# A change to a kernel

A Trainium2 kernel in Tile for eight cores. Each change is traced through the code before it is run; then its result is given, and at the end why.

## The inputs

From the reference program:

~~~python
D_MODEL = 1024
BATCH = 1
SEQ = 1024
DEPTH = 1
MEM_LEN = 256
MIX_WIDTH = D_MODEL
GDN_HEADS = 4
GDN_HEAD_DIM = 128
GDN_WIDTH = GDN_HEADS * GDN_HEAD_DIM
CFM_WIDTH = MIX_WIDTH - GDN_WIDTH
GDN_SHORT_CONV = 4
CHUNK = 64
CFM_KERNEL = 31
XATTN_HEADS = 4
XATTN_HEAD_DIM = D_MODEL // XATTN_HEADS
D_FF = 2816
FFN_CONV = 3
EPS = 1e-6
IN_COLS = 4 * GDN_WIDTH + 2 * GDN_HEADS + 2 * CFM_WIDTH
kernel_name = "hybrid_gdn_conformer_xattn_convffn"
_drawn_inputs = setup_float32
def setup_float32(seed: int = 0) -> dict:
    key = jax.random.key(0)
    ks = jax.random.split(key, 24)
    f32 = jnp.float32
    def nrm(k, shape, scale):
        return jax.random.normal(k, shape, f32) * scale
    x = nrm(ks[0], (BATCH, SEQ, D_MODEL), 1.0)
    mem = nrm(ks[1], (BATCH, MEM_LEN, D_MODEL), 1.0)
    norm_g = 1.0 + nrm(ks[2], (DEPTH, 6, D_MODEL), 0.05)
    w_in = nrm(ks[3], (DEPTH, D_MODEL, IN_COLS), D_MODEL ** -0.5)
    gdn_conv_w = nrm(ks[4], (DEPTH, GDN_SHORT_CONV, 3 * GDN_WIDTH), GDN_SHORT_CONV ** -0.5)
    gdn_a_log = jnp.log(jax.random.uniform(ks[5], (DEPTH, GDN_HEADS), f32, 1.0, 16.0))
    dt = jnp.exp(jax.random.uniform(ks[6], (DEPTH, GDN_HEADS), f32,
                                    math.log(1e-3), math.log(1e-1)))
    gdn_dt_bias = dt + jnp.log(-jnp.expm1(-dt))
    gdn_norm_g = 1.0 + nrm(ks[7], (DEPTH, GDN_HEAD_DIM), 0.05)
    cfm_dw_w = nrm(ks[8], (DEPTH, CFM_KERNEL, CFM_WIDTH), CFM_KERNEL ** -0.5)
    cfm_dw_b = nrm(ks[9], (DEPTH, CFM_WIDTH), 0.02)
    cfm_ln_g = 1.0 + nrm(ks[10], (DEPTH, CFM_WIDTH), 0.05)
    cfm_ln_b = nrm(ks[11], (DEPTH, CFM_WIDTH), 0.02)
    w_out = nrm(ks[12], (DEPTH, MIX_WIDTH, D_MODEL), MIX_WIDTH ** -0.5)
    mem_norm_g = 1.0 + nrm(ks[13], (DEPTH, D_MODEL), 0.05)
    xa_w_q = nrm(ks[14], (DEPTH, D_MODEL, D_MODEL), D_MODEL ** -0.5)
    xa_w_kv = nrm(ks[15], (DEPTH, D_MODEL, 2 * D_MODEL), D_MODEL ** -0.5)
    xa_w_o = nrm(ks[16], (DEPTH, D_MODEL, D_MODEL), D_MODEL ** -0.5)
    ffn_w_up = nrm(ks[17], (DEPTH, D_MODEL, 2 * D_FF), D_MODEL ** -0.5)
    ffn_conv_w = nrm(ks[18], (DEPTH, FFN_CONV, 2 * D_FF), FFN_CONV ** -0.5)
    ffn_conv_b = nrm(ks[19], (DEPTH, 2 * D_FF), 0.02)
    ffn_w_down = nrm(ks[20], (DEPTH, D_FF, D_MODEL), D_FF ** -0.5)
    return {"x": x, "mem": mem, "norm_g": norm_g, "w_in": w_in, "gdn_conv_w": gdn_conv_w,
            "gdn_a_log": gdn_a_log, "gdn_dt_bias": gdn_dt_bias, "gdn_norm_g": gdn_norm_g,
            "cfm_dw_w": cfm_dw_w, "cfm_dw_b": cfm_dw_b, "cfm_ln_g": cfm_ln_g, "cfm_ln_b": cfm_ln_b,
            "w_out": w_out, "mem_norm_g": mem_norm_g, "xa_w_q": xa_w_q, "xa_w_kv": xa_w_kv,
            "xa_w_o": xa_w_o, "ffn_w_up": ffn_w_up, "ffn_conv_w": ffn_conv_w,
            "ffn_conv_b": ffn_conv_b, "ffn_w_down": ffn_w_down}
def setup_float32(seed=0):
    import zlib
    import numpy as np
    out = dict(_drawn_inputs(seed))
    spreads = {}
    factors = {'cfm_ln_b': 4.841, 'ffn_conv_b': 4.067}
    for name, (base, spread) in spreads.items():
        noise = np.random.default_rng([zlib.crc32(name.encode()), seed]).standard_normal(out[name].shape)
        drawn = base * np.exp(spread * noise) if base else spread * noise
        out[name] = __import__('jax').numpy.asarray(drawn.astype(out[name].dtype))
    for name, factor in factors.items():
        out[name] = (out[name] * factor).astype(out[name].dtype)
    return out
def setup_inputs():
    return {k: jnp.asarray(v).astype(jnp.bfloat16) for k, v in setup_float32(0).items()}
~~~

## The kernel

This version passes the check below. Parts that the changes do not touch are left out, as marked.

~~~python
import ml_dtypes
import numpy as np
import concourse.bass as bass
from concourse import mybir
from concourse.libnrt import PhysicalAddress, get_dma_mask_from_physical, logical_to_physical_core_id
AF = mybir.ActivationFunctionType
ALU = mybir.AluOpType
AX = mybir.AxisListType
BF = mybir.dt.bfloat16
F32 = mybir.dt.float32
G8 = [list(range(8))]
EPS = 1e-6
# ... lines 13 to 35 left out
def kernel(tc, ins, outs):
# ... lines 37 to 39 left out
    ng = ins["norm_g"][0]
    w_in = ins["w_in"][0].rearrange("(k p) c -> p k c", p=128)
    out = outs[0][0]
    pid_s = nc.sync.partition_id()
    hd_s = nc.sync.snap(pid_s % 4)
    hf_s = nc.sync.snap(pid_s // 4)
    pid_v = nc.vector.partition_id()
    hd_v = nc.vector.snap(pid_v % 4)
    hf_v = nc.vector.snap(pid_v // 4)
    prev_v = nc.vector.snap((pid_v + 7) % 8)
    V, S, P, T = nc.vector, nc.scalar, nc.gpsimd, nc.tensor
    D = nc.sync.dma_start
    DA = nc.scalar.dma_start
    import contextlib
    es = contextlib.ExitStack()
    with es:
        cst = es.enter_context(tc.sbuf_pool(name="cst", bufs=1))
        mid = es.enter_context(tc.sbuf_pool(name="mid", bufs=1))
        wp = es.enter_context(tc.sbuf_pool(name="wp", bufs=1))
        pP = es.enter_context(tc.psum_pool(name="pP", bufs=2))
        pC = es.enter_context(tc.psum_pool(name="pC", bufs=2))
        pN = es.enter_context(tc.psum_pool(name="pN", bufs=1))
        pS = es.enter_context(tc.psum_pool(name="pS", bufs=1))
        pF = es.enter_context(tc.psum_pool(name="pF", bufs=2))
        def mkps(pool, tag):
            def f(dt=F32):
                n = (512 if dt == F32 else 1024)
                return pool.tile([128, n], dt, name="ps" + tag, tag=tag)
            return f
        psP, psC, psN, psS, psF = mkps(pP, "P"), mkps(pC, "C"), mkps(pN, "N"), mkps(pS, "S"), mkps(pF, "F")
        s_send = mid.tile([128, 128], BF, name="s_send")
# ... lines 71 to 87 stand in the diff
        cbd = nc.inline_tensor(_const_bf(), name="cbd")
        cfd = nc.inline_tensor(_const_f32(), name="cfd")
        cmd = nc.inline_tensor(_const_core(), name="cmd")
# ... lines 91 to 111 stand in the diff
        w_kv = ep.tile([128, 8, 256], BF, name="w_kv")
        dt_b = ep.tile([128, 8], BF, name="dt_b")
        wa_v = w_in[:, :, 0:2048].rearrange("p k (b c) -> p k b c", b=4)
        wa_t = w_a[:].rearrange("p k (b c) -> p k b c", b=4)
        def load_wa(k0, k1, b0, b1):
            for b in range(b0, b1):
                D(out=wa_t[:, k0:k1, b, :], in_=wa_v[:, k0:k1, b, bass.ds(hd_s * 128, 128)])
        warm = cst.tile([128, 1], F32, name="warm")
        V.memset(warm[:], 1.0)
# ... lines 121 to 127 stand in the diff
        DA(out=rowsg[:], in_=ng[0].rearrange("(a p) -> a p", p=128))
        DA(out=w_ab[:], in_=w_in[:, :, 2048:2056])
        D(out=xt[1][:], in_=x[bass.ds(hf_s * 512 + 128, 128), :])
        src = ins["gdn_conv_w"][0].rearrange("t (b c) -> t b c", b=3)
        for t in range(3):
            D(out=rows2[4 * t:4 * t + 4, :], in_=src[:, t, bass.ds(hd_s * 128, 128)])
        for n in range(2, 4):
            D(out=xt[n][:], in_=x[bass.ds(hf_s * 512 + 128 * n, 128), :])
        load_wa(0, 8, 1, 2)
        D(out=dt_b[:, 0:4], in_=ins["gdn_a_log"][0:1, :].to_broadcast([128, 4]))
        D(out=dt_b[:, 4:8], in_=ins["gdn_dt_bias"][0:1, :].to_broadcast([128, 4]))
        load_wa(0, 8, 0, 1)
# ... lines 140 to 156 stand in the diff
        D(out=w_kv[:, :, 0:128], in_=wkv[:, :, bass.ds(pid_s * 128, 128)])
        D(out=w_kv[:, :, 128:256], in_=wkv[:, :, bass.ds(pid_s * 128 + 1024, 128)])
        xres = mid.tile([128, 1024], BF, name="xres", tag="xres")
        g1b = mid.tile([128, 1024], BF, name="g1b")
        g3b = mid.tile([128, 1024], BF, name="g3b")
        g5b = mid.tile([128, 1024], BF, name="g5b")
        fcw = ins["ffn_conv_w"][0].rearrange("t (b p) -> (t b) p", p=128)
        wo_v = ins["w_out"][0].rearrange("(k p) c -> p k c", p=128)
        wq_v = ins["xa_w_q"][0].rearrange("(k p) c -> p k c", p=128)
        wxo_v = ins["xa_w_o"][0].rearrange("(k p) c -> p k c", p=128)
        for kk in (2, 3, 0, 1):
            D(out=w_out[:, 2 * kk:2 * kk + 2, :], in_=wo_v[:, 2 * kk:2 * kk + 2, :])
        D(out=xres[:], in_=x[bass.ds(pid_s * 128, 128), :])
        D(out=g1b[:], in_=ng[1:2, :].to_broadcast([128, 1024]))
        for kk in range(4):
            D(out=w_q[:, 2 * kk:2 * kk + 2, :], in_=wq_v[:, 2 * kk:2 * kk + 2, :])
        D(out=g3b[:], in_=ng[3:4, :].to_broadcast([128, 1024]))
        D(out=g5b[:], in_=ng[5:6, :].to_broadcast([128, 1024]))
        D(out=rows3[:], in_=fcw[0:88, :])
        D(out=rows4[0:44, :], in_=fcw[88:132, :])
        D(out=rows4[44:88, :], in_=ins["ffn_conv_b"][0].rearrange("(a p) -> a p", p=128))
        ones_b = cst.tile([128, 128], BF, name="ones_b")
        P.memset(ones_b[:], 1.0)
        ones_f = cst.tile([128, 128], F32, name="ones_f")
        P.memset(ones_f[:], 1.0)
        mhalf = cst.tile([128, 8], F32, name="mhalf")
        P.memset(mhalf[:], -0.5)
        ebase = cst.tile([128, 8], F32, name="ebase")
        P.memset(ebase[:], float(np.exp(1.0)))
        cnt = [0]
        last_pow = [None]
        def rstd(ss, n, inv, pool, parts=128, eps=EPS):
            cnt[0] += 1
            t = pool.tile([128, n], F32, name=f"rs{cnt[0]}")
            V.tensor_scalar(t[:parts], ss, inv, eps, ALU.mult, ALU.add)
            r = pool.tile([128, n], F32, name=f"rr{cnt[0]}")
            last_pow[0] = P.tensor_tensor(r[:parts], t[:parts], mhalf[:parts, 0:n], ALU.pow)
            return r
        def prstd(ss, pool, parts=128):
            cnt[0] += 1
            r = pool.tile([128, 1], F32, name=f"rp{cnt[0]}")
            V.tensor_scalar_add(r[:parts], ss, EPS)
            r2 = pool.tile([128, 1], F32, name=f"rq{cnt[0]}")
            P.tensor_tensor(r2[:parts], r[:parts], mhalf[:parts, 0:1], ALU.pow)
            return r2
        def to_cols(rows, nrow, name, pool, psn):
            p = psn(BF)
            n = nrow
            T.transpose(p[:, 0:nrow], rows[0:nrow, :], cb[0:nrow, 0:nrow])
            t = pool.tile([128, n], F32, name=name)
            V.tensor_copy(t[:], p[:, 0:nrow])
            return t
        def keep_warm(after, n):
            p = psN()
            with tc.issue_after(after.ins):
# ... lines 212 to 258 stand in the diff
        x_T(0)
        x_T(1)
        r_rows(0)
        phl = psN()
        for k in range(8):
            T.matmul(phl[:, 32 * k:32 * k + 32], xh[:, k * 128:(k + 1) * 128], drh[:], start=True, stop=True)
        V.tensor_tensor(xT[:, :, 0:32], phl[:, 0:256].rearrange("p (k t) -> p k t", k=8), g0[:, :, None].to_broadcast([128, 8, 32]), ALU.mult)
# ... lines 266 to 276 stand in the diff
            lo, w = (29, 259) if hh == 0 else (288, 256)
            p = psF()
# ... lines 279 to 291 stand in the diff
                return
            sq = ep.tile([128, 256], BF, name="sq", tag="sq", bufs=2)
            V.tensor_mul(sq[:], dst, dst)
            pn = l2ps()
            for n in range(2):
                T.matmul(pn[:, n:n + 1], sq[:, n * 128:(n + 1) * 128], ones_b[:, 0:1], start=True, stop=True)
            r = rstd(pn[:, 0:2], 2, 1.0, ep)
            dr = ep.tile([128, 2, 128], BF, name="dr", tag="dr", bufs=2)
# ... lines 300 to 305 stand in the diff
        for n in range(4):
            for k in range(8):
                T.matmul(pabv[:, n, :], xT[:, k, 32 + 128 * n:160 + 128 * n], w_ab[:, k, :], start=(k == 0), stop=(k == 7))
        zab = ep.tile([128, 4, 8], F32, name="zab")
        V.tensor_tensor(zab[:], pabv, r4[:, :, None].to_broadcast([128, 4, 8]), ALU.mult)
        zz = ep.tile([128, 2, 4], F32, name="zz")
        V.tensor_scalar(zz[:, 0], zab[:, :, bass.ds(hd_v, 1)].rearrange("p n o -> p (n o)"),
                        dt_b[:, bass.ds(hd_v + 4, 1)], None, ALU.add)
        V.tensor_copy(zz[:, 1], zab[:, :, bass.ds(hd_v + 4, 1)].rearrange("p n o -> p (n o)"))
# ... lines 315 to 333 stand in the diff
        V.scalar_tensor_tensor(lnb[:], zz[:, 1], 0.0, ll[:, 1], ALU.min, ALU.subtract)
        V.tensor_scalar(gneg[:], gneg[:], na[:, bass.ds(hd_v, 1)], -1.0, ALU.mult, ALU.mult)
        pgc = psS()
        T.matmul(pgc[:, 0:4], Uf, gneg[:], start=True, stop=True)
        T.matmul(pgc[:, 4:8], ones_f[:], gneg[:], start=True, stop=True)
        gcl = ep.tile([128, 2, 4], F32, name="gcl")
        V.tensor_copy(gcl[:], pgc[:, 0:8].rearrange("p (a n) -> p a n", a=2))
        vx = ep.tile([128, 5, 4], F32, name="vx")
        ngc = ep.tile([128, 4], F32, name="ngc")
        V.tensor_scalar_mul(ngc[:], gcl[:, 0], -1.0)
        V.tensor_add(vx[:, 0], gcl[:, 0], lnb[:])
        V.tensor_sub(vx[:, 1], gcl[:, 1], gcl[:, 0])
        V.tensor_copy(vx[:, 2], lnb[:])
        V.tensor_copy(vx[:, 3], gcl[:, 1])
        V.tensor_scalar_add(vx[:, 4], gcl[:, 0], float(np.log(128.0 ** -0.5)))
        fx = ep.tile([128, 5, 4], F32, name="fx")
        S.activation(fx[:], vx[:], AF.Exp)
        def expmat(rowv, name):
            dg = ep.tile([128, 4, 128], F32, name="dg" + name, tag="dg", bufs=1)
            diag(dg[:], rowv, 4, 128)
            pe = psS()
            pev = pe[:].rearrange("p (n t) -> p n t", n=4)
            T.matmul(pe[:], ident, cb[:, None, 128:256].to_broadcast([128, 4, 128]), start=True, stop=False)
            T.matmul(pe[:], ones_f[:], dg[:].rearrange("p n t -> p (n t)"), start=False, stop=True)
            e = ep.tile([128, 4, 128], BF, name="e" + name)
            for n in range(4):
                S.activation(e[:, n, :], pev[:, n, :], AF.Exp, bias=ngc[:, n:n + 1])
            return e
# ... lines 362 to 377 stand in the diff
        qf = ep.tile([128, 4, 128], BF, name="qf")
        AT = ep.tile([128, 4, 128], BF, name="AT")
        wu = ep.tile([128, 4, 256], BF, name="wu")
        def msk(lv):
            return cb[:, None, 256 + lv * 128:384 + lv * 128].to_broadcast([128, 2, 128])
        idb2 = cb[:, None, 0:128].to_broadcast([128, 2, 128])
# ... lines 384 to 387 left out
        def l_part(hh):
            sl = slice(2 * hh, 2 * hh + 2)
            pk = (psP, psC)[hh]()
# ... lines 391 to 393 left out
            V.tensor_tensor(LT[:], v2(pk), e1[:, sl, :], ALU.mult)
            nm = ep.tile([128, 2, 128], BF, name="Nm", tag=f"Nm{hh}", bufs=2)
            V.tensor_tensor(nm[:], LT[:], msk(0), ALU.mult)
            V.tensor_tensor(nm[:], nm[:], idb2, ALU.add)
            for lv in range(1, 7):
                BT[hh][lv] = ep.tile([128, 2, 128], BF, name=f"BT{hh}{lv}", tag=f"BT{hh}", bufs=5)
                V.tensor_tensor(BT[hh][lv][:], LT[:], msk(lv), ALU.mult)
            pm = (psP, psC)[hh](BF)
            mm = ep.tile([128, 2, 128], BF, name="Mm", tag=f"Mm{hh}", bufs=2)
            for n in range(2):
# ... lines 404 to 424 stand in the diff
            for hh in range(2):
                px = (psP, psC)[hh]()
                for n in range(2):
                    T.matmul(px[:, n * 128:(n + 1) * 128], BT[hh][lv][:, n, :], Mm[hh][:, n, :], start=True, stop=True)
                X[hh] = ep.tile([128, 2, 128], BF, name="X", tag=f"X{hh}", bufs=2)
                S.mul(X[hh][:], v2(px), -1.0)
            for hh in range(2):
                pn = (psP, psC)[hh]()
# ... lines 433 to 438 left out
                N2 = ep.tile([128, 2, 128], BF, name="Nm", tag=f"Nm{hh}", bufs=2)
                if not last:
                    M2 = ep.tile([128, 2, 128], BF, name="Mm", tag=f"Mm{hh}", bufs=2)
                    mv = pn[:, 256:512].rearrange("p (n t) -> p n t", n=2)
                    evac(hh, M2[:], mv)
# ... lines 444 to 449 stand in the diff
            p = psN(BF)
            for n in range(4):
                T.transpose(p[:, n * 128:(n + 1) * 128], src[:, n, :], ident)
            return p[:, 0:512].rearrange("p (n t) -> p n t", n=4)
        pkt = tok(kT)
        V.tensor_tensor(KV[:, :, 0:128], pkt, fb(0), ALU.mult)
        V.tensor_tensor(kd[:], pkt, fb(1), ALU.mult)
        V.tensor_tensor(KV[:, :, 128:256], tok(vT), fb(2), ALU.mult)
        V.tensor_tensor(qf[:], tok(qT), fb(4), ALU.mult)
        for hh in range(2):
            pq = psN()
            for n in range(2):
                T.matmul(pq[:, n * 128:(n + 1) * 128], kT[:, 2 * hh + n, :], qT[:, 2 * hh + n, :], start=True, stop=True)
            V.tensor_tensor(AT[:, 2 * hh:2 * hh + 2, :], v2(pq), e2[:, 2 * hh:2 * hh + 2, :], ALU.mult)
        PT = ep.tile([128, 4, 128], BF, name="PT")
        for hh in range(2):
            pw = (psP, psC)[hh]()
# ... lines 467 to 469 left out
            S.mul(wu[:, 2 * hh:2 * hh + 2, 0:128], pwv[:, :, 0:128], -1.0)
            V.tensor_copy(wu[:, 2 * hh:2 * hh + 2, 128:256], pwv[:, :, 128:256])
            pp = psN()
            ppv = v2(pp)
            for n in range(2 * hh, 2 * hh + 2):
                T.matmul(ppv[:, n - 2 * hh, :], wu[:, n, 0:128], kd[:, n, :], start=True, stop=True)
                V.scalar_tensor_tensor(PT[:, n, :], ident, fx[:, 3, n:n + 1], ppv[:, n - 2 * hh, :], ALU.mult, ALU.add)
        SG = [None] * 5
        for n in range(4):
            pc = psS()
# ... lines 480 to 482 left out
            if n < 3:
                SG[n + 1] = ep.tile([128, 256], BF, name=f"SG{n + 1}")
                V.tensor_copy(SG[n + 1][:, 0:128], pc[:, 0:128])
                T.matmul(pc[:, 128:256], PT[:, n, :], SG[n][:, 128:256] if n > 0 else ident, start=True, stop=True)
                S.copy(SG[n + 1][:, 128:256], pc[:, 128:256])
            else:
# ... lines 489 to 494 stand in the diff
            T.matmul(pqtv[:, n, :], qf[:, n, :], ident, start=True, stop=False)
            T.matmul(pqtv[:, n, :], wu[:, n, 0:128], AT[:, n, :], start=False, stop=True)
        QT = ep.tile([128, 4, 128], BF, name="QT")
        S.copy(QT[:], pqtv)
        pqg = psP()
# ... lines 500 to 502 left out
        QG = ep.tile([128, 4, 128], BF, name="QG")
        S.copy(QG[:, 1:4, :], pqgv[:, 1:4, :])
        zg = ep.tile([128, 4, 128], BF, name="zg")
        rh4 = ep.tile([128, 4], F32, name="rh4")
        V.tensor_scalar_mul(rh4[:], r4[:], 0.5)
        for n in range(4):
            pgt = psF()
            for k in range(8):
                T.matmul(pgt[:, 0:128], xT[:, k, 32 + 128 * n:160 + 128 * n], w_a[:, k, 384:512], start=(k == 0), stop=(k == 7))
            tg = ep.tile([128, 128], BF, name="tg", tag="tg", bufs=4)
            S.activation(tg[:], pgt[:, 0:128], AF.Tanh, scale=rh4[:, n:n + 1])
            zr = ep.tile([128, 128], BF, name="zr", tag="zr", bufs=4)
            S.activation(zr[:], pgt[:, 0:128], AF.Copy, scale=r4[:, n:n + 1])
# ... lines 516 to 522 stand in the diff
            drm.append(dr)
        mT = ep.tile([128, 8, 256], BF, name="mT", tag="xt2")
        for m in range(2):
            for hv in range(2):
                p = psC()
                pv = p[:].rearrange("p (k t) -> p k t", k=4)
                for k in range(4):
                    T.matmul(pv[:, k, :], memt[m][:, (4 * hv + k) * 128:(4 * hv + k + 1) * 128], drm[m][:], start=True, stop=True)
# ... lines 531 to 557 stand in the diff
        for n in range(4):
            pon = po[n // 2][:, (n % 2) * 128:(n % 2 + 1) * 128]
            T.matmul(pon, AT[:, n, :], wu[:, n, 128:256], start=True, stop=False)
            if n > 0:
                T.matmul(pon, QT[:, n, :], SG[n][:, 0:128], start=False, stop=False)
            po_i = T.matmul(pon, (QT if n == 0 else QG)[:, n, :], s_in[:], start=False, stop=True)
        keep_warm(po_i, 5)
        sso = ep.tile([128, 4], F32, name="sso")
        og = ep.tile([128, 4, 128], BF, name="og")
        jko = ep.tile([128, 128], BF, name="jko")
        for hh in (0, 1):
# ... lines 569 to 608 stand in the diff
            p = psS(BF)
            with tc.issue_after(po_i.ins):
                T.transpose(p[:, 0:88], rw[0:88, :], cb[0:88, 0:88])
# ... lines 612 to 624 stand in the diff
        cc.wait_inc(sem_kv, inc, acquire=[kv_all[:]])
        y = [psC(), psC()]
        for j in range(2):
            for b in range(4):
                T.matmul(y[j][:], cT[:, b, :], w_out[:, 4 + b, j * 512:(j + 1) * 512], start=(b == 0), stop=False)
        por = psN(BF)
        porv = por[:, 0:512].rearrange("p (n t) -> p n t", n=4)
        orv = ep.tile([128, 4, 128], BF, name="orv")
        orv_i = V.tensor_copy(orv[:], o_recv[:, bass.ds(hf_v * 4, 4), :])
        for n in range(4):
            T.transpose(porv[:, n, :], orv[:, n, :], ident)
        oT = mid.tile([128, 4, 128], BF, name="oT")
        V.tensor_scalar_mul(oT[:], porv, gng[:, 0:1])
# ... lines 638 to 640 left out
        keep_warm(y_i, 8)
        w_o = wp.tile([128, 8, 1024], BF, name="w_o", tag="C")
        epool.__exit__(None, None, None)
        lpool = es.enter_context(tc.sbuf_pool(name="late", bufs=1, reuse_waits="tile"))
        wup_v = ins["ffn_w_up"][0].rearrange("(k p) c -> p k c", p=128)
        wdn_v = ins["ffn_w_down"][0].rearrange("(k p) c -> p k c", p=128)
# ... lines 647 to 658 left out
        mp = es.enter_context(tc.sbuf_pool(name="mp", bufs=1))
        sp_last = [None]
        dma_dep = [None]
        def DQ(out, in_):
            with tc.issue_after(sp_last[0].ins) if sp_last[0] is not None else contextlib.nullcontext():
                sp_last[0] = D(out=out, in_=in_)
            if dma_dep[0] is not None:
                tc.add_manual_dep(sp_last[0].ins, dma_dep[0].ins.name,
# ... lines 667 to 677 left out
            load_up(i)
        for i in range(2):
            load_down(i)
# ... lines 681 to 687 stand in the diff
        DQ(out=w_up_t[3][:, :, 1, :], in_=wup_v[:, :, 2816 + 768:2816 + 1024])
        load_down(2)
        load_down(3)
# ... lines 691 to 696 left out
        jk2 = mid.tile([128, 512], BF, name="jk2")
        def gain_part(yb, gb):
# ... lines 699 to 701 left out
            for j in range(2):
                t = mp.tile([128, 512], F32, name="pt", tag="pt", bufs=2)
                S.activation(jk2[:], yb[j][:], AF.Square, scale=1.0 / 32, accum_out=c0[:, j:j + 1])
                if j == 1:
                    r = rsum(c0, f"r{cnt[0]}")
                with tc.issue_after(ct_i[0].ins) if j == 1 else contextlib.nullcontext():
                    V.tensor_tensor(t[:], yb[j][:], gb[:, j * 512:(j + 1) * 512], ALU.mult)
                yg.append(t)
            return yg, r
        ct_i = [None]
        def rsum(c, name):
            t = mp.tile([128, 1], F32, name="ct" + name)
            ct_i[0] = V.tensor_scalar(t[:], c[:, 0:1], c[:, 1:2], EPS, ALU.add, ALU.add)
# ... lines 715 to 717 left out
        def resid(yb, gb, hin, gcol, hout, dstT, scaled):
            yg, r = gain_part(yb, gb)
            c1 = mp.tile([128, 2], F32, name=f"c1{cnt[0]}")
            for j in range(2):
                sl = slice(j * 512, (j + 1) * 512)
# ... lines 723 to 731 left out
            for k0, k1, psn in ((0, 4, psF), (4, 6, psF), (6, 8, psN)):
                p = psn()
                pv = p[:].rearrange("p (k t) -> p k t", k=4)
# ... lines 735 to 760 left out
        def q_proj(h):
            p = psP()
            pv = p[:, 0:256].rearrange("p (c t) -> p c t", c=2)
# ... lines 764 to 821 left out
        for i in range(2):
            pv = up_ps(i)
            up(pv, i, 2, 130)
            early.append(pv)
        inc = cc.remote_dma_broadcast_einops(hl_recv[:], hl_send[:], remote_sem=sem_hl, repeat="R p f -> S p R f")
        cc.wait_inc(sem_hl, inc, acquire=[hl_recv[:]], expected_ns=2000)
# ... lines 828 to 835 left out
        c2ctx = tc.collective(replica_groups=G8, shared_outs=[fin[:]], sems=2)
# ... lines 837 to 841 left out
        for i in range(22):
            if i < 2:
                pv = early[i]
                up(pv, i, 0, 2)
            else:
                pv = up_ps(i)
                up(pv, i, 0, 130)
            u = []
            for j in range(2):
                blk = i + 22 * j
                t0 = mp.tile([128, 128], F32, name=f"t0{j}", tag=f"t0{j}", bufs=3)
# ... lines 853 to 864 left out
        for j in range(2):
            sl = slice(j * 512, (j + 1) * 512)
            V.scalar_tensor_tensor(ob[:, sl], yg[j][:], r5[:, 0:1], h2[:, sl], ALU.mult, ALU.add)
        for arm in tc.SwitchCoreId([mybir.EngineType.Pool]):
# ... lines 869 to 871 left out
            pa = PhysicalAddress.from_phys(root, node_id=arm.node_id_4)
            for j in range(2):
                sl = slice(j * 512, (j + 1) * 512)
                c2.remote_dma(fin[:, r, sl], ob[:, sl], remote_sem=c2.sems[j], pid=pa.pnc, routing_id=pa.rid,
                              dma_engine_mask=get_dma_mask_from_physical(me, root))
            for j in range(2):
                if r == 0:
# ... lines 879 to 882 left out
                    c2.wait_inc(c2.sems[j], tot, acquire=[fin[:, :, j * 512:(j + 1) * 512]])
        for j in range(2):
            sl = slice(j * 512, (j + 1) * 512)
            D(out=out.rearrange("(r p) c -> p r c", p=128)[:, :, sl], in_=fin[:, :, sl])
        c2ctx.__exit__(None, None, None)
~~~

## The check

Each version is built for the chip and then run in the instruction-level simulator with its race detector on. The run must end, and the outputs must be finite and agree with the reference within bounds. A version can fail by a data race, a semaphore race, a deadlock, NaN or inf, wrong values, a read of memory that it has not written, or a refusal by the build. The simulator fills memory that was never written with NaN and refuses most reads of bytes that still belong to an earlier tile. Tile gives a tile its slot at its first write; tiles of one tag take their slots in the order in which the code first writes them, while other ready work may be reordered; a deadlock over slots is found when the kernel is built. The race detector takes semaphore waits and drains, with what follows from them, as order. Queue order serves between TensorE's matmuls and transposes, except in the row-tile case below; on another engine it does not order a compute instruction's write after an earlier compute instruction's read, whatever the distance. It also counts as data races, when nothing orders them, two engines on one PSUM bank and 32-partition quadrant, reads included; two matmuls from different row tiles of one tiling mode into one bank and quadrant; and two Pool instructions in which different Q7 cores both read or both write the same 16 partitions, the cores being counted from each operand's start partition. A wait on an engine's compute instruction covers its earlier compute instructions. Most reads of SBUF or PSUM bytes last written under another tensor's name are refused, padding included.

## Change 1, to the kernel above

~~~diff
--- before.py
+++ after.py
@@ -71,17 +71,18 @@
         s_recv = mid.tile([128, 8, 128], BF, name="s_recv")
         o_send = mid.tile([128, 8, 128], BF, name="o_send")
         o_recv = mid.tile([128, 8, 128], BF, name="o_recv")
+        c_recv = mid.tile([128, 8, 128], BF, name="c_recv")
         kv_send = mid.tile([128, 512], BF, name="kv_send")
         kv_all = mid.tile([128, 8, 512], BF, name="kv_all")
         hl_send = mid.tile([128, 16], BF, name="hl_send")
         hl_recv = mid.tile([128, 8, 16], BF, name="hl_recv")
         cctx = tc.collective(
             replica_groups=G8,
-            shared_outs=[s_recv[:], o_recv[:], kv_all[:], hl_recv[:]],
-            sems=4,
+            shared_outs=[s_recv[:], c_recv[:], o_recv[:], kv_all[:], hl_recv[:]],
+            sems=5,
         )
         cc = cctx.__enter__()
-        sem_s, sem_o, sem_kv, sem_hl = cc.sems
+        sem_s, sem_c, sem_o, sem_kv, sem_hl = cc.sems
         cb = cst.tile([128, 9 * 128], BF, name="cb")
         cf = cst.tile([128, 256], F32, name="cf")
         cm = cst.tile([128, 2], F32, name="cm")
@@ -91,21 +92,20 @@
         ident = cb[:, 0:128]
         identf = cf[:, 0:128]
         Uf = cf[:, 128:256]
-        dgc2 = wp.tile([128, 2, 31, 128], BF, name="dgc2", tag="C")
         w_q = wp.tile([128, 8, 1024], BF, name="w_q", tag="B")
         w_out = wp.tile([128, 8, 1024], BF, name="w_out", tag="A")
         epool = tc.sbuf_pool(name="early", bufs=1)
         ep = epool.__enter__()
-        w_cfm = ep.tile([128, 8, 1024], BF, name="w_cfm")
+        w_cfm = ep.tile([128, 8, 256], BF, name="w_cfm")
         w_a = ep.tile([128, 8, 512], BF, name="w_a")
         xt = [ep.tile([128, 1024], BF, name=f"xt{n}", tag="xt", bufs=4) for n in range(4)]
         xT = ep.tile([128, 8, 544], BF, name="xT")
         w_ab = ep.tile([128, 8, 8], BF, name="w_ab")
         xh = ep.tile([32, 1024], BF, name="xh")
-        rows1 = ep.tile([124, 128], BF, name="rows1")
+        rows1 = ep.tile([31, 128], BF, name="rows1")
         rows2 = ep.tile([12, 128], BF, name="rows2")
         rowsg = ep.tile([8, 128], BF, name="rowsg")
-        rows2b = ep.tile([37, 128], BF, name="rows2b")
+        rows2b = ep.tile([34, 128], BF, name="rows2b")
         rows3 = ep.tile([88, 128], BF, name="rows3")
         rows4 = ep.tile([88, 128], BF, name="rows4")
         memt = [ep.tile([128, 1024], BF, name=f"memt{m}", tag="xt", bufs=4) for m in range(2)]
@@ -121,7 +121,7 @@
         wz = ep.tile([128, 512], BF, name="wz")
         V.memset(wz[:], 0.0)
         DA(out=cb[:, 0:128], in_=cbd[:, 0:128])
-        S.activation(warm[:], warm[:], AF.Ln)
+        S.activation(warm[:], warm[:], AF.Tanh)
         D(out=xh[:], in_=x[bass.ds(hf_s * 480, 32), :])
         D(out=xt[0][:], in_=x[bass.ds(hf_s * 512, 128), :])
         D(out=cm[:], in_=cmd[bass.ds(pid_s, 1)].rearrange("a p f -> (a p) f"))
@@ -140,17 +140,17 @@
         load_wa(0, 8, 2, 3)
         D(out=cf[:], in_=cfd[:, :])
         D(out=cb[:, 128:], in_=cbd[:, 128:])
-        D(out=rows1[:], in_=ins["cfm_dw_w"][0].rearrange("t (b p) -> (t b) p", p=128))
-        for kk in range(4):
-            D(out=w_cfm[:, 2 * kk:2 * kk + 2, :], in_=w_in[:, 2 * kk:2 * kk + 2, 2056:3080])
+        D(out=rows1[:], in_=ins["cfm_dw_w"][0][:, bass.ds(hd_s * 128, 128)])
+        for a in (1, 0):
+            D(out=w_cfm[:, :, a * 128:(a + 1) * 128], in_=w_in[:, :, bass.ds(hd_s * 128 + (2056 + 512 * a), 128)])
         load_wa(0, 8, 3, 4)
-        D(out=rows2b[0:4, :], in_=ins["cfm_dw_b"][0].rearrange("(a p) -> a p", p=128))
-        D(out=rows2b[4:8, :], in_=ins["cfm_ln_g"][0].rearrange("(a p) -> a p", p=128))
-        D(out=rows2b[8:12, :], in_=ins["cfm_ln_b"][0].rearrange("(a p) -> a p", p=128))
-        D(out=rows2b[12:20, :], in_=ng[2].rearrange("(a p) -> a p", p=128))
-        D(out=rows2b[20:28, :], in_=ng[4].rearrange("(a p) -> a p", p=128))
-        D(out=rows2b[28:36, :], in_=ins["mem_norm_g"][0].rearrange("(a p) -> a p", p=128))
-        D(out=rows2b[36:37, :], in_=ins["gdn_norm_g"][0:1, :])
+        D(out=rows2b[0:1, :], in_=ins["cfm_dw_b"][0:1, bass.ds(hd_s * 128, 128)])
+        D(out=rows2b[1:5, :], in_=ins["cfm_ln_g"][0].rearrange("(a p) -> a p", p=128))
+        D(out=rows2b[5:9, :], in_=ins["cfm_ln_b"][0].rearrange("(a p) -> a p", p=128))
+        D(out=rows2b[9:17, :], in_=ng[2].rearrange("(a p) -> a p", p=128))
+        D(out=rows2b[17:25, :], in_=ng[4].rearrange("(a p) -> a p", p=128))
+        D(out=rows2b[25:33, :], in_=ins["mem_norm_g"][0].rearrange("(a p) -> a p", p=128))
+        D(out=rows2b[33:34, :], in_=ins["gdn_norm_g"][0:1, :])
         for m in range(2):
             D(out=memt[m][:], in_=mem[m * 128:(m + 1) * 128, :])
         wkv = ins["xa_w_kv"][0].rearrange("(k p) c -> p k c", p=128)
@@ -212,47 +212,52 @@
                 for _ in range(n):
                     T.matmul(p[:], ident, cb[:, 0:512], start=True, stop=True)
         g0 = cst.tile([128, 8], F32, name="g0")
-        junk = ep.tile([128, 1024], BF, name="junk")
+        junk = ep.tile([32, 1024], BF, name="junk")
+        junk2 = ep.tile([128, 1024], BF, name="junk2")
         ssx = ep.tile([128, 8], F32, name="ssx")
         def diag(dst, col, n, w):
             src_ = col if n is None else col[:, :, None].to_broadcast([128, n, w])
             pat = [[-1, w]] if n is None else [[0, n], [-1, w]]
             return P.affine_select(dst, src_, pattern=pat, compare_op=ALU.is_equal, fill=0.0, base=0, channel_multiplier=1)
         pz = psN()
-        for _ in range(9):
-            T.matmul(pz[:], ones_b[:], wz[:], start=True, stop=True)
+        for _ in range(3):
+            wz_i = T.matmul(pz[:], ones_b[:], wz[:], start=True, stop=True)
         p0 = psS(BF)
-        T.transpose(p0[:, 0:8], rowsg[0:8, :], cb[0:8, 0:8])
+        with tc.issue_after(wz_i.ins):
+            g0_i = T.transpose(p0[:, 0:8], rowsg[0:8, :], cb[0:8, 0:8])
         V.tensor_copy(g0[:], p0[:, 0:8])
+        with tc.issue_after(g0_i.ins):
+            for _ in range(3):
+                T.matmul(pz[:], ones_b[:], wz[:], start=True, stop=True)
         V.scalar_tensor_tensor(junk[:32], xh[:], 1.0 / 1024, xh[:], ALU.mult, ALU.mult, accum_out=ssx[:32, 7:8])
         rhl = prstd(ssx[:32, 7:8], ep, 32)
         P.tensor_tensor(rhl[:32], rhl[:32], cm[0:32, 0:1], ALU.mult)
         drh = ep.tile([32, 32], BF, name="drh")
-        P.affine_select(drh[:], rhl[:32, 0:1].to_broadcast([32, 32]), pattern=[[-1, 32]],
+        drh_i = P.affine_select(drh[:], rhl[:32, 0:1].to_broadcast([32, 32]), pattern=[[-1, 32]],
                         compare_op=ALU.is_equal, fill=0.0, base=0, channel_multiplier=1)
         r4 = ep.tile([128, 4], F32, name="r4")
         t4 = ep.tile([128, 4], F32, name="t4")
         rB = ep.tile([128, 544], BF, name="rB")
         P.memset(rB[:, 0:32], 1.0)
+        xe_i = [None] * 8
+        pool_i = [drh_i]
         def x_T(n):
-            S.activation(junk[:], xt[n][:], AF.Square, scale=1.0 / 32, accum_out=ssx[:, n:n + 1])
+            S.activation(junk2[:], xt[n][:], AF.Square, scale=1.0 / 32, accum_out=ssx[:, n:n + 1])
             for hv in range(2):
                 p = (psP, psC)[hv]()
                 pv = p[:].rearrange("p (k t) -> p k t", k=4)
                 for k in range(4):
                     T.matmul(pv[:, k, :], xt[n][:, (4 * hv + k) * 128:(4 * hv + k + 1) * 128], ident, start=True, stop=True)
-                if n < 3 or hv == 0:
-                    V.tensor_tensor(xT[:, 4 * hv:4 * hv + 4, 32 + 128 * n:160 + 128 * n], pv,
-                                    g0[:, 4 * hv:4 * hv + 4, None].to_broadcast([128, 4, 128]), ALU.mult)
-                else:
-                    for k in range(4):
-                        S.activation(xT[:, 4 * hv + k, 32 + 128 * n:160 + 128 * n], pv[:, k, :], AF.Copy, scale=g0[:, 4 * hv + k:4 * hv + k + 1])
+                xe_i[2 * n + hv] = V.tensor_tensor(xT[:, 4 * hv:4 * hv + 4, 32 + 128 * n:160 + 128 * n], pv,
+                                                   g0[:, 4 * hv:4 * hv + 4, None].to_broadcast([128, 4, 128]), ALU.mult)
         def r_rows(hh):
             sl = slice(2 * hh, 2 * hh + 2)
-            V.tensor_scalar_add(t4[:, sl], ssx[:, sl], EPS)
-            P.tensor_tensor(r4[:, sl], t4[:, sl], mhalf[:, 0:2], ALU.pow)
+            with tc.issue_after(xe_i[4 * hh + 2].ins):
+                V.tensor_scalar_add(t4[:, sl], ssx[:, sl], EPS)
             dr = ep.tile([128, 2, 128], BF, name="drx", tag="drx", bufs=2)
-            diag(dr[:], r4[:, sl], 2, 128)
+            with tc.issue_after(pool_i[0].ins):
+                P.tensor_tensor(r4[:, sl], t4[:, sl], mhalf[:, 0:2], ALU.pow)
+                pool_i[0] = diag(dr[:], r4[:, sl], 2, 128)
             p = psN()
             T.matmul(p[:, 0:256], ones_b[:], dr[:].rearrange("p b t -> p (b t)"), start=True, stop=True)
             S.copy(rB[:, 32 + 256 * hh:288 + 256 * hh], p[:, 0:256])
@@ -266,11 +271,13 @@
         pr2 = to_cols(rows2, 12, "pr2", ep, psS)
         V.tensor_scalar_mul(pr2[:], pr2[:], 0.5)
         dgq = ep.tile([128, 12, 128], BF, name="dgq")
-        diag(dgq[:, 4:8], pr2[:, 4:8], 4, 128)
+        with tc.issue_after(pool_i[0].ins):
+            pool_i[0] = diag(dgq[:, 4:8], pr2[:, 4:8], 4, 128)
         x_T(2)
         x_T(3)
         r_rows(1)
-        diag(dgq[:, 0:4], pr2[:, 0:4], 4, 128)
+        with tc.issue_after(pool_i[0].ins):
+            diag(dgq[:, 8:12], pr2[:, 8:12], 4, 128)
         zT = ep.tile([128, 3, 516], BF, name="zT")
         qkvT = ep.tile([128, 3, 4, 128], BF, name="qkvT")
         def proj(b, hh):
@@ -279,13 +286,14 @@
             for k in range(8):
                 T.matmul(p[:, 0:w], w_a[:, k, b * 128:(b + 1) * 128], xT[:, k, lo:lo + w], start=(k == 0), stop=(k == 7))
             V.tensor_tensor(zT[:, b, lo - 29:lo - 29 + w], p[:, 0:w], rB[:, lo:lo + w], ALU.mult)
-        def conv(b, hh, l2ps=None):
-            p2 = (psP, psC)[hh]()
+        tanh_i = [None]
+        def conv(b, hh, l2ps=None, after=None, ps=None):
+            p2 = (ps or (psP, psC)[hh])()
             for t in range(4):
                 T.matmul(p2[:, 0:256], dgq[:, 4 * b + t, :], zT[:, b, 256 * hh + t:256 * hh + t + 256], start=(t == 0), stop=(t == 3))
             th = ep.tile([128, 256], BF, name="thq", tag="thq", bufs=2)
-            with tc.issue_after(ln_i.ins):
-                S.activation(th[:], p2[:, 0:256], AF.Tanh)
+            with tc.issue_after(after.ins) if after is not None else contextlib.nullcontext():
+                tanh_i[0] = S.activation(th[:], p2[:, 0:256], AF.Tanh)
             dst = qkvT[:, b, 2 * hh:2 * hh + 2, :].rearrange("p n t -> p (n t)")
             V.scalar_tensor_tensor(dst, th[:], 1.0, p2[:, 0:256], ALU.add, ALU.mult)
             if l2ps is None:
@@ -300,6 +308,8 @@
             last_pow[0] = diag(dr[:], r, 2, 128)
             T.matmul(pn[:, 0:256], ones_b[:], dr[:].rearrange("p b t -> p (b t)"), start=True, stop=True)
             V.tensor_tensor(dst, dst, pn[:, 0:256], ALU.mult)
+        nz = ep.tile([128, 4], F32, name="nz")
+        V.tensor_copy(nz[:, 0:1], mhalf[:, bass.ds(hd_v + 4, 1)])
         proj(1, 0)
         pab = psS()
         pabv = pab[:, 0:32].rearrange("p (n c) -> p n c", n=4)
@@ -315,19 +325,15 @@
         sc = ep.tile([128, 2, 4], F32, name="sc")
         V.scalar_tensor_tensor(sc[:], zz[:], -1.0, zz[:], ALU.mult, ALU.min)
         ee = ep.tile([128, 2, 4], F32, name="ee")
-        P.tensor_tensor(ee[:].rearrange("p a n -> p (a n)"), ebase[:], sc[:].rearrange("p a n -> p (a n)"), ALU.pow)
+        na = ep.tile([128, 4], F32, name="na")
         ll = ep.tile([128, 2, 4], F32, name="ll")
-        ln_i = S.activation(ll[:], ee[:], AF.Ln, bias=ones_f[:, 0:1])
-        al = ep.tile([128, 4], F32, name="al")
-        V.tensor_copy(al[:], dt_b[:, 0:4])
-        na = ep.tile([128, 4], F32, name="na")
-        P.tensor_tensor(na[:], ebase[:, 0:4], al[:], ALU.pow)
+        conv(1, 0, psN)
+        with tc.issue_after(tanh_i[0].ins):
+            S.activation(ee[:], sc[:], AF.Exp)
+            S.activation(na[:], dt_b[:, 0:4], AF.Exp)
+            ln_i = S.activation(ll[:], ee[:], AF.Ln, bias=ones_f[:, 0:1])
         proj(1, 1)
-        conv(1, 0, psN)
-        proj(0, 0)
-        conv(1, 1, psN)
-        proj(0, 1)
-        diag(dgq[:, 8:12], pr2[:, 8:12], 4, 128)
+        conv(1, 1, psN, ln_i)
         gneg = ep.tile([128, 4], F32, name="gneg")
         lnb = ep.tile([128, 4], F32, name="lnb")
         V.scalar_tensor_tensor(gneg[:], zz[:, 0], 0.0, ll[:, 0], ALU.max, ALU.add)
@@ -362,16 +368,9 @@
         e1 = expmat(vx[:, 0], "1")
         def evac(i, dst, srcv):
             (S.copy if i % 2 == 0 else V.tensor_copy)(dst, srcv)
-        conv(0, 0, psS)
-        conv(0, 1, psS)
-        for hh in range(2):
-            proj(2, hh)
-            conv(2, hh)
-        dww = to_cols(rows1, 124, "dww", ep, psN)
-        dwwb = ep.tile([128, 31, 4], BF, name="dwwb")
-        V.tensor_scalar_mul(dwwb[:], dww[:].rearrange("p (t b) -> p t b", b=4), 0.5)
         l2_pow = last_pow[0]
-        e2 = expmat(vx[:, 4], "2")
+        dww = to_cols(rows1, 31, "dww", ep, psN)
+        V.tensor_scalar_mul(dww[:], dww[:], 0.5)
         qT, kT, vT = qkvT[:, 0], qkvT[:, 1], qkvT[:, 2]
         KV = ep.tile([128, 4, 256], BF, name="KV")
         kd = ep.tile([128, 4, 128], BF, name="kd")
@@ -404,21 +403,18 @@
                 T.transpose(pm[:, n * 128:(n + 1) * 128], nm[:, n, :], ident)
             S.copy(mm[:], pm[:, 0:256].rearrange("p (n t) -> p n t", n=2))
             Nm[hh], Mm[hh] = nm, mm
-        dgc = []
-        for b in range(4):
-            dgb = ep.tile([128, 31, 128], BF, name=f"dgc{b}") if b < 2 else dgc2[:, b - 2]
-            with tc.issue_after(l2_pow.ins):
-                for t0, t1 in ((0, 8), (8, 16), (16, 24), (24, 31)):
-                    P.affine_select(dgb[:, t0:t1, :], dwwb[:, t0:t1, b:b + 1].to_broadcast([128, t1 - t0, 128]),
-                                    pattern=[[0, t1 - t0], [-1, 128]], compare_op=ALU.is_equal, fill=0.0, base=0, channel_multiplier=1)
-            dgc.append(dgb)
+        dgc = ep.tile([128, 31, 128], BF, name="dgc")
+        with tc.issue_after(l2_pow.ins):
+            for t0, t1 in ((0, 8), (8, 16), (16, 24), (24, 31)):
+                P.affine_select(dgc[:, t0:t1, :], dww[:, t0:t1, None].to_broadcast([128, t1 - t0, 128]),
+                                pattern=[[0, t1 - t0], [-1, 128]], compare_op=ALU.is_equal, fill=0.0, base=0, channel_multiplier=1)
         l_part(0)
         l_part(1)
-        pr = to_cols(rows2b, 37, "pr", cst, psS)
-        dwb, lng, lnbi = pr[:, 0:4], pr[:, 4:8], pr[:, 8:12]
-        g2, g4, gm, gng = pr[:, 12:20], pr[:, 20:28], pr[:, 28:36], pr[:, 36:37]
-        V.tensor_scalar_mul(pr[:, 4:12], pr[:, 4:12], 0.5)
-        V.tensor_scalar_mul(pr[:, 36:37], pr[:, 36:37], 0.5)
+        pr = to_cols(rows2b, 34, "pr", cst, psS)
+        dwb, lng, lnbi = pr[:, 0:1], pr[:, 1:5], pr[:, 5:9]
+        g2, g4, gm, gng = pr[:, 9:17], pr[:, 17:25], pr[:, 25:33], pr[:, 33:34]
+        V.tensor_scalar_mul(pr[:, 1:9], pr[:, 1:9], 0.5)
+        V.tensor_scalar_mul(pr[:, 33:34], pr[:, 33:34], 0.5)
         for lv in range(1, 7):
             last = lv == 6
             X = [None, None]
@@ -444,6 +440,14 @@
                     Mm[hh] = M2
                 V.tensor_tensor(N2[:], Nm[hh][:], v2(pn), ALU.add)
                 Nm[hh] = N2
+        for b in (2, 0):
+            proj(b, 0)
+            proj(b, 1)
+            if b == 0:
+                diag(dgq[:, 0:4], pr2[:, 0:4], 4, 128)
+            for hh in range(2):
+                conv(b, hh, psS if b == 0 else None, None, psF)
+        e2 = expmat(vx[:, 4], "2")
         def fb(i):
             return fx[:, i, :, None].to_broadcast([128, 4, 128])
         def tok(src):
@@ -489,6 +493,52 @@
                 V.tensor_copy(s_send[:], pc[:, 0:128])
         inc = cc.remote_dma_broadcast_einops(s_recv[:], s_send[:], remote_sem=sem_s, repeat="R p f -> S p R f")
         cc.wait_inc(sem_s, inc, acquire=[s_recv[:]], expected_ns=2000)
+        cg = ep.tile([128, 544], BF, name="cg")
+        ct_ = ep.tile([128, 2, 544], BF, name="ctmp")
+        c_send = ep.tile([128, 8, 128], BF, name="c_send")
+        P.memset(c_send[:], 0.0)
+        P.memset(o_send[:], 0.0)
+        phc = psN()
+        for a in (1, 0):
+            pcf = psF()
+            for k in range(8):
+                T.matmul(phc[:, 32 * a:32 * a + 32], w_cfm[:, k, a * 128:(a + 1) * 128], xT[:, k, 0:32], start=(k == 0), stop=(k == 7))
+            for k in range(8):
+                T.matmul(pcf[:], w_cfm[:, k, a * 128:(a + 1) * 128], xT[:, k, 32:544], start=(k == 0), stop=(k == 7))
+            V.tensor_tensor(ct_[:, a, 32:544], pcf[:], rB[:, 32:544], ALU.mult)
+        V.tensor_copy(ct_[:, :, 0:32], phc[:, 0:64].rearrange("p (a t) -> p a t", a=2))
+        S.activation(ct_[:, 1, :], ct_[:, 1, :], AF.Tanh, scale=0.5)
+        V.scalar_tensor_tensor(cg[:], ct_[:, 1, :], 1.0, ct_[:, 0, :], ALU.add, ALU.mult)
+        pcv = psF()
+        for t in range(31):
+            T.matmul(pcv[:], dgc[:, t, :], cg[:, 2 + t:514 + t], start=(t == 0), stop=(t == 30))
+        V.tensor_scalar(c_send[:, bass.ds(hf_v * 4, 4), :], pcv[:].rearrange("p (n t) -> p n t", n=4), dwb[:, 0:1], None, ALU.add)
+        inc = cc.remote_dma_broadcast_einops(c_recv[:], c_send[:], remote_sem=sem_c, rearrange="R p S f -> S p R f")
+        cc.wait_inc(sem_c, inc, acquire=[c_recv[:]], expected_ns=2000)
+        cv = ep.tile([128, 4, 128], BF, name="cv", tag="e1")
+        cv_i = V.tensor_copy(cv[:], c_recv[:, bass.ds(hf_v * 4, 4), :])
+        pmu = psF()
+        for b in range(4):
+            T.matmul(pmu[:, 0:128], ones_b[:], cv[:, b, :], start=(b == 0), stop=(b == 3))
+        xc = ep.tile([128, 4, 128], F32, name="xc", tag="dg", bufs=1)
+        V.scalar_tensor_tensor(xc[:], pmu[:, None, 0:128].to_broadcast([128, 4, 128]), -1.0 / 512, cv[:], ALU.mult, ALU.add)
+        xs = ep.tile([128, 4, 128], BF, name="xs")
+        S.activation(xs[:], xc[:], AF.Square)
+        pvr = psF()
+        for b in range(4):
+            T.matmul(pvr[:, 128:129], xs[:, b, :], ones_b[:, 0:1], start=(b == 0), stop=(b == 3))
+        rl = rstd(pvr[:, 128:129], 1, 1.0 / 512, ep)
+        dl = ep.tile([128, 128], F32, name="dl")
+        V.tensor_scalar_mul(dl[:], identf, rl[:, 0:1])
+        T.matmul(pvr[:, 0:128], ones_f[:], dl[:], start=True, stop=True)
+        cT = mid.tile([128, 4, 128], BF, name="cT")
+        vc = ep.tile([128, 4, 128], BF, name="vc")
+        tcf = ep.tile([128, 4, 128], BF, name="tcf")
+        V.tensor_tensor(xc[:], xc[:], pvr[:, None, 0:128].to_broadcast([128, 4, 128]), ALU.mult)
+        for b in range(4):
+            S.activation(tcf[:, b, :], xc[:, b, :], AF.Tanh, scale=lng[:, b:b + 1], bias=lnbi[:, b:b + 1])
+            V.tensor_scalar(vc[:, b, :], xc[:, b, :], lng[:, b:b + 1], lnbi[:, b:b + 1], ALU.mult, ALU.add)
+        V.scalar_tensor_tensor(cT[:], tcf[:], 1.0, vc[:], ALU.add, ALU.mult)
         pqt = psP()
         pqtv = pqt[:].rearrange("p (n t) -> p n t", n=4)
         for n in range(4):
@@ -516,7 +566,7 @@
             V.scalar_tensor_tensor(zg[:, n, :], tg[:], 1.0, zr[:], ALU.add, ALU.mult)
         drm = []
         for m in range(2):
-            S.activation(junk[:], memt[m][:], AF.Square, scale=1.0 / 32, accum_out=ssx[:, 4 + m:5 + m])
+            S.activation(junk2[:], memt[m][:], AF.Square, scale=1.0 / 32, accum_out=ssx[:, 4 + m:5 + m])
             r = prstd(ssx[:, 4 + m:5 + m], ep)
             dr = ep.tile([128, 128], BF, name=f"drm{m}")
             diag(dr[:], r[:, 0:1].to_broadcast([128, 128]), None, 128)
@@ -531,27 +581,6 @@
                 S.copy(mT[:, 4 * hv:4 * hv + 4, m * 128:(m + 1) * 128], pv)
         for k in range(8):
             P.tensor_scalar(w_kv[:, k, :], w_kv[:, k, :], gm[:, k:k + 1], None, ALU.mult)
-        xl = ep.tile([128, 8, 160], BF, name="xl", tag="dgq")
-        V.tensor_tensor(xl[:], xT[:, :, bass.ds(hd_v * 128, 160)], rB[:, None, bass.ds(hd_v * 128, 160)].rearrange("p o t -> p o t").to_broadcast([128, 8, 160]), ALU.mult)
-        P.memset(o_send[:], 0.0)
-        cg = ep.tile([128, 4, 160], BF, name="cg")
-        for b in range(4):
-            pa = psF()
-            for half in (1, 0):
-                col = half * 512 + b * 128
-                for k in range(8):
-                    T.matmul(pa[:, half * 160:half * 160 + 160], w_cfm[:, k, col:col + 128], xl[:, k, :], start=(k == 0), stop=(k == 7))
-            th = ep.tile([128, 160], BF, name="th", tag="th", bufs=2)
-            S.activation(th[:], pa[:, 160:320], AF.Tanh, scale=0.5)
-            ca = ep.tile([128, 160], BF, name="ca", tag="ca", bufs=2)
-            S.copy(ca[:], pa[:, 0:160])
-            V.scalar_tensor_tensor(cg[:, b, :], th[:], 1.0, ca[:], ALU.add, ALU.mult)
-        cv = ep.tile([128, 4, 128], BF, name="cv", tag="e1")
-        for b in range(4):
-            pcv = psF()
-            for t in range(31):
-                T.matmul(pcv[:, 0:128], dgc[b][:, t, :], cg[:, b, 2 + t:130 + t], start=(t == 0), stop=(t == 30))
-            S.activation(cv[:, b, :], pcv[:, 0:128], AF.Identity, bias=dwb[:, b:b + 1])
         s_in = ep.tile([128, 128], BF, name="s_in")
         s_in_i = V.tensor_scalar_mul(s_in[:], s_recv[:, bass.ds(hd_v, 1), :].rearrange("p o f -> p (o f)"), cm[:, 0:1])
         po = [psP(), psP()]
@@ -569,40 +598,10 @@
             for n in (2 * hh, 2 * hh + 1):
                 jko_i = S.activation(jko[:], po[hh][:, (n % 2) * 128:(n % 2 + 1) * 128], AF.Square, accum_out=sso[:, n:n + 1])
             og_i = V.tensor_tensor(og[:, 2 * hh:2 * hh + 2, :], v2(po[hh]), zg[:, 2 * hh:2 * hh + 2, :], ALU.mult)
-        with tc.issue_after(s_in_i.ins):
-            pmu = psF()
-            for b in range(4):
-                T.matmul(pmu[:, 0:128], ones_b[:], cv[:, b, :], start=(b == 0), stop=(b == 3))
-            xc = ep.tile([128, 4, 128], F32, name="xc", tag="dg", bufs=1)
-            V.scalar_tensor_tensor(xc[:], pmu[:, None, 0:128].to_broadcast([128, 4, 128]), -1.0 / 512, cv[:], ALU.mult, ALU.add)
-            xs = ep.tile([128, 4, 128], BF, name="xs", tag="e2")
-            with tc.issue_after(jko_i.ins):
-                S.activation(xs[:], xc[:], AF.Square)
-            pvr = psF()
-            for b in range(4):
-                pvr_i = T.matmul(pvr[:, 128:129], xs[:, b, :], ones_b[:, 0:1], start=(b == 0), stop=(b == 3))
-            with tc.issue_after(og_i.ins):
-                rl = rstd(pvr[:, 128:129], 1, 1.0 / 512, ep)
-                ln_pow = last_pow[0]
         ro = rstd(sso[:], 4, 1.0 / 128, ep)
         os_i = V.tensor_tensor(o_send[:, bass.ds(hf_v * 4, 4), :], og[:], ro[:, :, None].to_broadcast([128, 4, 128]), ALU.mult)
         inc = cc.remote_dma_broadcast_einops(o_recv[:], o_send[:], remote_sem=sem_o, rearrange="R p S f -> S p R f")
         cc.wait_inc(sem_o, inc, acquire=[o_recv[:]], expected_ns=2000)
-        with tc.issue_after(og_i.ins):
-            if True:
-                dl = ep.tile([128, 128], F32, name="dl")
-                V.tensor_scalar_mul(dl[:], identf, rl[:, 0:1])
-                T.matmul(pvr[:, 0:128], ones_f[:], dl[:], start=True, stop=True)
-                cT = mid.tile([128, 4, 128], BF, name="cT")
-                vc = ep.tile([128, 4, 128], BF, name="vc")
-                tcf = ep.tile([128, 4, 128], BF, name="tcf")
-                for b in range(4):
-                    V.tensor_tensor(xc[:, b, :], xc[:, b, :], pvr[:, 0:128], ALU.mult)
-                for b in range(4):
-                    S.activation(tcf[:, b, :], xc[:, b, :], AF.Tanh, scale=lng[:, b:b + 1], bias=lnbi[:, b:b + 1])
-                    V.tensor_scalar(vc[:, b, :], xc[:, b, :], lng[:, b:b + 1], lnbi[:, b:b + 1], ALU.mult, ALU.add)
-                for b in range(4):
-                    V.scalar_tensor_tensor(cT[:, b, :], tcf[:, b, :], 1.0, vc[:, b, :], ALU.add, ALU.mult)
         f3 = cst.tile([128, 88], F32, name="f3")
         f4 = cst.tile([128, 88], F32, name="f4")
         for t_, rw in ((f3, rows3), (f4, rows4)):
@@ -612,13 +611,12 @@
             with tc.issue_after(os_i.ins):
                 V.tensor_copy(t_[:], p[:, 0:88])
         pkk = psP()
-        with tc.issue_after(pvr_i.ins):
+        with tc.issue_after(po_i.ins):
             for k in range(8):
                 T.matmul(pkk[:, 0:256], w_kv[:, k, 0:128], mT[:, k, :], start=(k == 0), stop=(k == 7))
             for m in range(2):
                 for k in range(8):
                     kv_i = T.matmul(pkk[:, 256 + m * 128:384 + m * 128], mT[:, k, m * 128:(m + 1) * 128], w_kv[:, k, 128:256], start=(k == 0), stop=(k == 7))
-        keep_warm(kv_i, 6)
         with tc.issue_after(jko_i.ins):
             S.copy(kv_send[:], pkk[:])
         inc = cc.remote_dma_broadcast_einops(kv_all[:], kv_send[:], remote_sem=sem_kv, repeat="R p f -> S p R f")
@@ -681,7 +679,7 @@
         dma_dep[0] = s_in_i
         load_up(2)
         DQ(out=w_up_t[3][:, :, 0, :], in_=wup_v[:, :, 768:1024])
-        dma_dep[0] = ln_pow
+        dma_dep[0] = s_in_i
         for kk in range(4):
             DQ(out=w_o[:, 2 * kk:2 * kk + 2, :], in_=wxo_v[:, 2 * kk:2 * kk + 2, :])
         dma_dep[0] = orv_i
~~~

### Trace

1. The diff, hunk by hunk.
 - `mid` gains `c_recv`; the collective gets a fifth shared output and semaphore `sem_c`.
 - `dgc2` (tag "C") goes; `w_cfm` becomes [128,8,256], `rows1` 31 rows, `rows2b` 34 rows.
 - The warm activation becomes Tanh; loads take this core's 128-channel block; `rows2b` rows are renumbered.
 - `junk` splits into `junk`/`junk2`; `pz` warming is split; `x_T` evacuates on VectorE only; `issue_after` edges are added.
 - `dgq` diagonals are reordered; `conv` gains `after` and `ps`; `nz` is added.
 - `ee` and `na` come from Exp on ScalarE; `conv(1,0)` moves ahead of them.
 - conv/proj of blocks 2 and 0, and `e2`, move after the level loop; `dww`, `dgc` shrink; `pr` is re-indexed.
 - The conformer part becomes one block per core, exchanged through `c_send`/`c_recv`; its norm moves up. The old block, `xl`, `th`, `ca` and one `keep_warm` go; `pkk` follows `po_i`; a `dma_dep` changes.

2. Input slices. `bass.ds(hd_s * 128 + (2056 + 512 * a), 128)` for a=1, hd=3 is columns 2952 to 3079, and IN_COLS is 3080. For a=0, hd=0 it is 2056 to 2183. Value and gate halves both use block hd. `rows1` takes 31 taps by block hd, so `to_cols(rows1, 31, ...)` gives [128,31]; its in-place 0.5 compensates for cg = (tanh+1)*a. In bounds.

3. Are the `rows2b` rows and `pr` slices consistent? Rows: bias 0, ln_g 1-4, ln_b 5-8, ng[2] 9-16, ng[4] 17-24, mem norm 25-32, gdn norm 33. Slices are `pr[:, 0:1]`, `1:5`, `5:9`, `9:17`, `17:25`, `25:33`, `33:34`. Halving covers 1:9 and 33:34, as 4:12 and 36:37 did. All 34 rows are written before the transpose reads them. Agreed.

4. Early edges. `r_rows(0)` uses `xe_i[2]`, set by `x_T(1)`, hv 0; `r_rows(1)` uses `xe_i[6]`, set by `x_T(3)`. Both are traced earlier. `pool_i[0]` starts as `drh_i` and is only advanced to earlier Pool instructions. `g0_i` follows `wz_i`, and the later three matmuls follow `g0_i`. `tanh_i[0]` exists because `conv(1, 0, psN)` precedes its use, and `ln_i` precedes `conv(1, 1, psN, ln_i)`. Every edge points backward, so they close no cycle among themselves.

5. Decay values. Before, ee = e**sc and na = e**a_log by Pool pow; now `AF.Exp` of `sc` and of `dt_b[:, 0:4]`. Same numbers; `dt_b` was loaded by DMA. `nz` copies `mhalf[:, hd+4]`, at most column 7 of 8, after the full memset. Nothing printed reads `nz`.

6. Does anything need q or v before the delayed convs? `l_part` lines shown use `e1`, masks and `pk`; its producer lines are left out. The printed readers of qT and vT are `tok(qT)`, `tok(vT)` and the AT product, all after the moved loop. `e2` is read only by the AT product, after `expmat(vx[:, 4], "2")`. `dgq[:, 8:12]` and `[:, 4:8]` are written early; `[:, 0:4]` is written between `proj(0, 1)` and `conv(0, 0)`. Each conv reads a written third.

7. PSUM slots. In the loop psF gives proj, proj, conv, conv per block, each read by VectorE and then free; the `pn` in psS is freed by the final multiply. Conformer: `phc` in psN; pcf, pcf, pcv, pmu, pvr, then four `pgt` in psF. `pvr` holds one of two slots until the xc multiply, which does not depend on `pgt`. No slot waits on a later tile.

8. Accumulation in `phc`: a=1 runs 8 matmuls to columns 32-63, then a=0 runs 8 to 0-31. The Trainium skill's PSUM page says a first matmul's start clears the bank's written bits and not its data; the a=1 group is complete by then, so its sums survive. Its only reader is the copy after the loop, which Tile makes wait on both. `pcf` is another bank.

9. The convolution by numbers. `xT` columns 0-31 are the halo, already normalised through `drh`, hence the raw copy of `phc`; for the first half the `cm` factor governs it. Columns 32-543 are multiplied by `rB`. Output t at tap j reads cg[2+t+j]: tap 30 reads the token's own column 32+t; the last read is 514+30 = 544, the width. `ct_` is fully written before Tanh. A 512-column fp32 output is exactly one bank.

10. Does the exchange route correctly? Core r sends block r%4, tokens of half r//4. The write `c_send[:, bass.ds(hf_v * 4, 4), :]` places token group n in destination slot hf*4+n; other slots hold the Pool zeros. Receiver s takes `c_recv[:, hf*4 : hf*4+4]`: the four senders of its half, in block order 0 to 3, with its own 128 tokens. That matches `cT[:, b, :]` against `w_out[:, 4 + b, ...]`.

11. Semaphore: `sem_c` is its own entry among `sems=5`, unpacked in position, with one send and one wait; o and kv keep separate ones. `cv` reads `c_recv` after `acquire=[c_recv[:]]`. No increments mix.

12. `c_send` sits in `ep`, while other send buffers sit in `mid`. Could "late" tiles overwrite it while the remote DMA still reads? The release of a Tile buffer depends on all its accessors, and the broadcast is one; `reuse_waits="tile"` attaches those waits per tile. How the remote DMA's read completion reaches that release is inside the builder and not printed. It remains the least certain spot.

13. Tag reuse. `cv` on "e1": e1's printed readers are in `l_part`, long done. `xc` on "dg" follows dg1 and dg2 in first-write order, with e2 still earlier than xc. `xs` no longer shares "e2". `w_o` is now the first tile of tag "C", so its load meets no earlier tile.

14. Norm: `pvr[:, 128:129]` is read into `rl` before the `dl` product writes columns 0-127; Tile orders the pair. The merged multiplies have one PSUM input and SBUF xc. Pool touches only SBUF. The per-partition scalars are fp32 columns.

15. Removed names: printed lines no longer use `pvr_i`, `ln_pow`, `dwwb` or `al`. Space: `w_cfm` frees 12288 bytes and one `dgc` 7936; additions in `ep` (junk2 2048, ct_ 2176, c_send 2048, xs 1024) are smaller. `mid` grows 2048 for `c_recv` into the late phase, whose total cannot be formed.

16. Forecast: indices, routing, constants and orders all close. The riskiest new access is the remote read of `c_send` inside the pool freed before "late", closed by the release depending on every accessor of the tile. Next is the 2 KiB growth of `mid`. A pass is the likelier result.

Verdict before the run: it passes the check (chance of passing: 77 in 100).

### Result

The version passed the check.

## Why change 1 passed

A near version read memory that it had not written, or went out of bounds:

~~~text
concourse.bass_interp.WorkerFailure: Worker process crashed during simulation: 1 (exit code 1), 2 (exit code 1), 3 (exit code 1), 4 (exit code 1), 5 (exit code 1), 6 (exit code 1), 7 (exit code 1), 8 (exit code 1)
Worker 1 raised RuntimeError: Attempt to read data for sbuf tensor o_send_124 (id: 8) accessed memory that's uninitialized
(The other workers' errors are in this exception's `raised`, and on stderr.)
~~~

From that version to this one:

~~~diff
--- before.py
+++ after.py
@@ -498,4 +498,5 @@
         c_send = ep.tile([128, 8, 128], BF, name="c_send")
         P.memset(c_send[:], 0.0)
+        P.memset(o_send[:], 0.0)
         phc = psN()
         for a in (1, 0):
~~~

The weak place is `o_send`, a [128, 8, 128] tile. `os_i` writes only `o_send[:, bass.ds(hf_v * 4, 4), :]`, four of its eight slots on each core. The broadcast with `rearrange="R p S f -> S p R f"` takes `o_send[:]` whole, because each slot goes to one receiver.

Change 1 deletes the old conformer block, and with it the line `P.memset(o_send[:], 0.0)` that stood after `xl`. The same line is added again after `P.memset(c_send[:], 0.0)`. It fills all eight slots, and Tile orders it before `os_i` and before the send, since all three touch that tile. In the kernel before the change the line after `xl` gave the same protection.

The near version differs only in lacking this memset, and its run stopped with "Attempt to read data for sbuf tensor o_send_124" and "uninitialized". The message does not name the instruction; the broadcast is the likely reader. All eight workers are listed, which fits four unwritten slots on each core. The zeros are never used as values: a receiver reads only `o_recv[:, bass.ds(hf_v * 4, 4), :]`, the senders of its own half. The rule is the check's refusal to read unwritten memory, stated with the check and shown by the message.

The trace in hindsight. The forecast was right, but the trace never looked at `o_send`: step 1 omits its memset from the hunks, and step 15 lists removed names without listing what the deleted block had initialised. Step 10 made the right test on `c_send` ("other slots hold the Pool zeros") and not on its sibling tile. Step 6 leaned on left-out lines of `l_part`. Step 12 left open the release of `c_send`, and step 15 the 2048 bytes added to `mid`; the pass settles both for this build and simulator run. A run on a chip: not run.

To carry over. When a deleted block is replaced, list the initialisations that lay inside it. For a send buffer that each core fills only in part, check that a full write still precedes the whole-tile send.
